# A change to a kernel

A Trainium2 kernel in Tile. Each change is traced through the code before it is run; then its result is given, and at the end why.

## The inputs

From the reference program:

~~~python
D_MODEL = 2048
BATCH = 1
SEQ = 512
DEPTH = 2
N_MIXERS = 2
N_SSD_LAYERS = (DEPTH + 1) // 2
N_SB_LAYERS = DEPTH // 2
PLE_DIM = 256
SSD_EXPAND = 2
SSD_D_INNER = SSD_EXPAND * D_MODEL
SSD_HEAD_DIM = 64
SSD_N_HEADS = SSD_D_INNER // SSD_HEAD_DIM
SSD_N_GROUPS = 8
SSD_HEADS_PER_GROUP = SSD_N_HEADS // SSD_N_GROUPS
SSD_D_STATE = 128
SSD_D_CONV = 4
SSD_CHUNK = 128
SSD_CONV_DIM = SSD_D_INNER + 2 * SSD_N_GROUPS * SSD_D_STATE
SSD_IN_DIM = SSD_D_INNER + SSD_CONV_DIM + SSD_N_HEADS
SB_HEAD_DIM = 128
SB_N_HEADS = D_MODEL // SB_HEAD_DIM
SB_WIDTH = SB_N_HEADS * SB_HEAD_DIM
SB_QBLOCK = 128
NORM_EPS = 1e-6
GATED_NORM_EPS = 1e-5
kernel_name = "ssd_stickbreaking_interleaved_ple"
_drawn_inputs = setup_inputs
def setup_inputs(seed: int = 0) -> dict:
    key = jax.random.key(seed)
    ks = jax.random.split(key, 24)
    f32 = jnp.float32
    nrm = lambda k, shape, sc: jax.random.normal(k, shape, f32) * sc
    dt0 = jnp.exp(jax.random.uniform(ks[7], (N_SSD_LAYERS, SSD_N_HEADS), f32)
                  * (math.log(0.1) - math.log(0.001)) + math.log(0.001))
    return {
        "x": nrm(ks[0], (BATCH, SEQ, D_MODEL), 1.0),
        "p": nrm(ks[1], (DEPTH, BATCH, SEQ, PLE_DIM), 1.0),
        "norm_w": 1.0 + nrm(ks[2], (DEPTH, D_MODEL), 0.02),
        "ssd_in_w": nrm(ks[3], (N_SSD_LAYERS, D_MODEL, SSD_IN_DIM), D_MODEL ** -0.5),
        "ssd_conv_w": nrm(ks[4], (N_SSD_LAYERS, SSD_D_CONV, SSD_CONV_DIM), SSD_D_CONV ** -0.5),
        "ssd_conv_b": nrm(ks[5], (N_SSD_LAYERS, SSD_CONV_DIM), 0.02),
        "ssd_dt_bias": dt0 + jnp.log(-jnp.expm1(-dt0)),
        "ssd_a_log": jnp.log(jax.random.uniform(ks[8], (N_SSD_LAYERS, SSD_N_HEADS), f32, 1.0, 16.0)),
        "ssd_d": 1.0 + nrm(ks[9], (N_SSD_LAYERS, SSD_N_HEADS), 0.02),
        "ssd_gnorm_w": 1.0 + nrm(ks[10], (N_SSD_LAYERS, SSD_D_INNER), 0.02),
        "ssd_out_w": nrm(ks[11], (N_SSD_LAYERS, SSD_D_INNER, D_MODEL), SSD_D_INNER ** -0.5),
        "sb_in_w": nrm(ks[12], (N_SB_LAYERS, D_MODEL, 4 * SB_WIDTH), D_MODEL ** -0.5),
        "sb_qn_w": 1.0 + nrm(ks[13], (N_SB_LAYERS, SB_HEAD_DIM), 0.02),
        "sb_kn_w": 1.0 + nrm(ks[14], (N_SB_LAYERS, SB_HEAD_DIM), 0.02),
        "sb_out_w": nrm(ks[15], (N_SB_LAYERS, SB_WIDTH, D_MODEL), SB_WIDTH ** -0.5),
        "ple_norm_w": 1.0 + nrm(ks[16], (DEPTH, D_MODEL), 0.02),
        "ple_gate_w": nrm(ks[17], (DEPTH, D_MODEL, D_MODEL), D_MODEL ** -0.5),
        "ple_proj_w": nrm(ks[18], (DEPTH, PLE_DIM, D_MODEL), 0.5 * PLE_DIM ** -0.5),
    }
def setup_inputs(seed=0):
    import zlib
    import numpy as np
    out = dict(_drawn_inputs(seed))
    spreads = {}
    factors = {'ssd_conv_b': 2.789,
     'ssd_d': 5.352,
     'ssd_gnorm_w': 4.082,
     'sb_qn_w': 8.0,
     'sb_kn_w': 8.0,
     'ple_norm_w': 8.0}
    for name, (base, spread) in spreads.items():
        noise = np.random.default_rng([zlib.crc32(name.encode()), seed]).standard_normal(out[name].shape)
        drawn = base * np.exp(spread * noise) if base else spread * noise
        out[name] = __import__('jax').numpy.asarray(drawn.astype(out[name].dtype))
    for name, factor in factors.items():
        out[name] = (out[name] * factor).astype(out[name].dtype)
    return out
~~~

## The kernel

This version passes the check below. Parts that the changes do not touch are left out, as marked.

~~~python
from contextlib import ExitStack
import numpy as np
import concourse.bass as bass
import concourse.tile as tile
from concourse import mybir
from concourse._compat import with_exitstack
F32 = mybir.dt.float32
F32R = mybir.dt.float32r
AF = mybir.ActivationFunctionType
ALU = mybir.AluOpType
PSUM = bass.MemoryType.PSUM
DRAM = bass.MemoryType.DRAM
P = 128
T = 512
D = 2048
KT = D // P
NG = 8
HG = 8
NH = 64
NC = 4
AH = 16
EARLY = 5
EARLY_SB = 8
LN_SET = "natural_log_exp_and_others"
class Flow:
    def __init__(self, tc):
        self.tc, self.t, self.prev, self.jobs = tc, 0.0, None, []
    def _queue(self, ins, us):
        if self.prev is not None:
            self.tc.add_manual_dep(
                ins.ins,
                self.prev,
                mybir.DependencyInfo(mybir.DependencyClass.NoSync, mybir.DependencyReason.DATA),
                reason="order",
            )
        self.prev = ins.ins.name
        self.t += us
    def mm(self, out, lhsT, rhs, start=True, stop=True):
        n = int(np.prod(rhs.shape[1:]))
        rows = n if rhs.dtype == F32R else 4 * n
        self._queue(self.tc.nc.tensor.matmul(out, lhsT, rhs, start=start, stop=stop), rows / 2370.0)
    def transpose(self, out, src, ident):
        self._queue(self.tc.nc.tensor.transpose(out, src, ident), 0.22)
    def spawn(self, job):
        entry = [self.t, job]
        self.jobs.append(entry)
        self._run(entry)
    def _run(self, entry):
        while entry[0] <= self.t:
            try:
                entry[0] = self.t + next(entry[1])
            except StopIteration:
                self.jobs.remove(entry)
                return
    def poll(self):
        for entry in list(self.jobs):
            self._run(entry)
    def drain(self):
        while self.jobs:
            self.t = max(self.t, min(e[0] for e in self.jobs))
            self.poll()
@with_exitstack
def trunk(
    ctx: ExitStack, tc: tile.TileContext, xT, pT, vecs, hvecs, consts, w_dt, w_in, w_out, w_sb, w_v, w_sbo, w_gate, w_ple, out
):
    nc = tc.nc
    V, S, G = nc.vector, nc.scalar, nc.gpsimd
    fl = Flow(tc)
    cpool = ctx.enter_context(tc.tile_pool(name="cpool", bufs=1))
    act = ctx.enter_context(tc.tile_pool(name="act", bufs=1))
    wp = ctx.enter_context(tc.tile_pool(name="wp", bufs=3))
    rp = ctx.enter_context(tc.tile_pool(name="rp", bufs=1))
    mmp = ctx.enter_context(tc.tile_pool(name="mmp", bufs=4, space=PSUM))
    pxp = ctx.enter_context(tc.tile_pool(name="pxp", bufs=4, space=PSUM))
    dram = ctx.enter_context(tc.tile_pool(name="dram", bufs=1, space=DRAM))
    y_d = dram.tile([32 * P, T], F32, name="y_d")
    o_d = dram.tile([AH * P, T], F32, name="o_d")
    ac_d = dram.tile([NH, T], F32, name="ac_d")
    h_d = dram.tile([EARLY * P, T], F32, name="h_d")
    def px(name="px"):
        return pxp.tile([P, T], F32, tag="px", name=name)
    S.preload_act_table_set("exp_and_others")
    cst = cpool.tile([P, 4, P], F32, name="cst")
    vec = cpool.tile([P, 410], F32, name="vec")
    hv = cpool.tile([NH, 2], F32, name="hv")
    nc.sync.dma_start(vec, vecs)
    ident, tri, up, ones = cst[:, 0, :], cst[:, 1, :], cst[:, 2, :], cst[:, 3, :]
    cstr = cpool.tile([P, 4, P], F32R, name="cstr")
    up_r, low_r, r128, r512 = (cstr[:, i, :] for i in range(4))
    nw = [vec[:, 0:16], vec[:, 16:32]]
    plw = [vec[:, 32:48], vec[:, 48:64]]
    gnw = vec[:, 64:96]
    dsk = vec[:, 96:128]
# ... lines 94 to 96 left out
    eps6 = cpool.tile([P, 2], F32, name="eps6")
    V.memset(eps6[:, 0:1], 1e-6)
    V.memset(eps6[:, 1:2], 1e-5)
    onesd = cpool.tile([P, P], F32, name="onesd")
    V.memset(onesd, 1.0 / D)
    def block(src, offset=4000):
        with tc.high_priority(offset=offset):
            raw = wp.tile([P, 8, P], F32, tag="raw", name="raw", bufs=2)
            nc.sync.dma_start(raw, src)
            wh = wp.tile([P, 8, P], F32R, tag="wh", name="wh")
            S.copy(wh, raw)
            wl = wp.tile([P, 8, P], F32R, tag="wl", name="wl")
            V.tensor_tensor(wl, raw, wh.bitcast(F32), op=ALU.subtract)
        return wh, wl
    def split(dst_h, dst_l, src, scale=None):
        if scale is None:
            S.copy(dst_h, src)
            V.tensor_tensor(dst_l, src, dst_h.bitcast(F32), op=ALU.subtract)
        else:
            S.activation(dst_h, src, AF.Copy, scale=scale)
            V.scalar_tensor_tensor(dst_l, src, scale, dst_h.bitcast(F32), op0=ALU.mult, op1=ALU.subtract)
    def act_tiles(k):
        return (
            act.tile([P, T], F32R, tag=f"ah{k}", name=f"ah{k}"),
            act.tile([P, T], F32R, tag=f"al{k}", name=f"al{k}"),
        )
    def staged(pool, tags, src, k0, k1):
        acts = []
        for k in range(k0, k1):
            tag, bufs = tags[k % len(tags)]
            raw = pool.tile([P, T], F32, tag=tag, name="stg", bufs=bufs)
            nc.sync.dma_start(raw, src[k * P : (k + 1) * P, :])
            acts.append(act_tiles(k % KT))
            split(*acts[-1], raw)
        return acts
    def mm3(ps, wh, wl, xh, xl, start=True, stop=True):
        fl.mm(ps, wh, xh, start=start, stop=False)
        fl.mm(ps, wh, xl, start=False, stop=False)
        fl.mm(ps, wl, xh, start=False, stop=stop)
    def mm2(ps, w, xh, xl, start=True, stop=True):
        fl.mm(ps, w, xh, start=start, stop=False)
        fl.mm(ps, w, xl, start=False, stop=stop)
    def unit(src, acts):
        ps = mmp.tile([P, T], F32, tag="mm", name="mm")
        n = len(acts)
        for b in range(n // 8):
            wh, wl = block(src[:, 8 * b : 8 * b + 8, :])
            for k in range(8):
                kk = 8 * b + k
                mm3(ps, wh[:, k, :], wl[:, k, :], acts[kk][0], acts[kk][1], kk == 0, kk == n - 1)
                fl.poll()
        return ps
    def rsqrt(dst, ps, eps):
        a = rp.tile([P, T], F32, tag="rsa", name="rsa")
        S.activation(a, ps, AF.Ln, bias=eps)
        S.activation(dst, a, AF.Exp, scale=-0.5)
        V.tensor_tensor(a, dst, dst, op=ALU.mult)
        V.scalar_tensor_tensor(a, ps, eps, a, op0=ALU.add, op1=ALU.mult)
        V.tensor_scalar(a, a, -0.5, 1.5, op0=ALU.mult, op1=ALU.add)
        V.tensor_tensor(dst, dst, a, op=ALU.mult)
    def act_set(name):
        with tc.high_priority(offset=100000):
            tc.keep_in_program_order(S.preload_act_table_set(name))
    def silu(dst, half, tmp):
        S.activation(tmp, half, AF.Tanh)
        S.activation(tmp, tmp, AF.Identity, bias=1.0)
        G.tensor_tensor(dst, half, tmp, op=ALU.mult)
    def row_scale(rbc, ssq, delay):
        yield delay
        ps = px("px_n")
        fl.mm(ps, onesd, ssq)
        rsqrt(rbc, ps, eps6[:, 0:1])
    def start_row_scale(ssq, delay=5.0):
        rbc = rp.tile([P, T], F32, tag="rbc", name="rbc", bufs=2)
        fl.spawn(row_scale(rbc, ssq, delay))
        return rbc
    with ExitStack() as st:
        sp = st.enter_context(tc.tile_pool(name="sp", bufs=1))
        def tmp(name):
            return sp.tile([P, T], F32, tag="tmp", name=name, bufs=3)
        acts = []
        ssq = rp.tile([P, T], F32, tag="ssq", name="ssq")
        xs_ = []
        for k in range(KT):
            xk = sp.tile([P, T], F32, tag=f"xc{k % 4}", name="xk", bufs=2)
            nc.sync.dma_start(xk, xT[k * P : (k + 1) * P, :])
            xs_.append(xk)
            if k == 0:
                dwh, dwl = block(w_dt, 0)
            elif k == 1:
                bwh, bwl = block(w_in[0][:, 0:8, :], 0)
                nc.sync.dma_start(cst, consts)
                nc.sync.dma_start(hv, hvecs)
            elif k == 6:
                bw2 = block(w_in[0][:, 8:16, :], 0)
            ah, al = act_tiles(k)
            split(ah, al, xk, scale=nw[0][:, k : k + 1])
            acts.append((ah, al))
            if k == 0:
                S.activation(ssq, xk, AF.Square)
            else:
                sq = tmp("sq")
                S.activation(sq, xk, AF.Square)
                (G if k % 2 else V).tensor_tensor(ssq, ssq, sq, op=ALU.add)
        V.tensor_copy(up_r, up)
        V.tensor_copy(low_r, tri)
        V.tensor_scalar(r128, ones, 1.0 / 128.0, None, op0=ALU.mult)
        V.tensor_scalar(r512, ones, 1.0 / 512.0, None, op0=ALU.mult)
        psd = mmp.tile([P, T], F32, tag="mm", name="psd")
        psB = mmp.tile([P, T], F32, tag="mm", name="psB")
# ... lines 207 to 213 left out
        rbc = start_row_scale(ssq, 0.5)
        fl.drain()
        dtt = sp.tile([P, NC, NH], F32, name="dtt")
        adtt = sp.tile([P, NC, NH], F32, name="adtt")
        act_ = sp.tile([P, NC, NH], F32, name="act_")
        dte = sp.tile([P, NC, NH], F32, name="dte")
        cdb = sp.tile([P, NC, NH], F32, name="cdb")
        def dt_job():
            def d_(name, tag):
                return sp.tile([NH, T], F32, tag=tag, name=name)
# ... lines 224 to 238 left out
            na = sp.tile([NH, 1], F32, name="na")
# ... lines 240 to 265 left out
        for i in range(2):
            xr = sp.tile([P, T + 3], F32, name=f"xr{i}")
# ... lines 268 to 270 left out
        def conv(ps, u, dst):
            nonlocal n_conv
            xr = xrs[n_conv % 2]
            n_conv += 1
            V.tensor_tensor(xr[:, 3 : T + 3], ps, rbc, op=ALU.mult)
            cv = tmp("cv")
            S.activation(cv, xr[:, 3 : T + 3], AF.Identity, bias=cb[:, u : u + 1], scale=cw[:, u, 3:4])
            for tap in (2, 1, 0):
                V.scalar_tensor_tensor(cv, xr[:, tap : tap + T], cw[:, u, tap : tap + 1], cv, op0=ALU.mult, op1=ALU.add)
            silu(dst, cv, tmp("sg"))
        def scan(g, BT, CT, xc, zs):
# ... lines 282 to 284 left out
            for c in range(NC):
# ... lines 286 to 288 left out
                xd = sp.tile([P, HG, 64], F32, tag=f"xdt{c}", name=f"xdt{c}")
# ... lines 290 to 296 left out
                if c < NC - 1:
                    w_ = sp.tile([P, HG, 64], F32, tag="xw", name="xw")
                    G.tensor_tensor(w_, xd, dte[:, c, hs].unsqueeze(2).broadcast_to([P, HG, 64]), op=ALU.mult)
                    wh_ = sp.tile([P, T], F32R, tag="xwh", name="xwh")
                    wl_ = sp.tile([P, T], F32R, tag="xwl", name="xwl")
                    split(wh_, wl_, w_.rearrange("p h q -> p (h q)"))
                    xw.append((wh_, wl_))
                if c == 1:
# ... lines 305 to 308 left out
                    scT = sp.tile([P, NC, P], F32, tag="scT", name="scT")
# ... lines 310 to 315 left out
                    Bh = sp.tile([P, (NC - 1) * P], F32R, tag="Bh", name="Bh")
                    Bl = sp.tile([P, (NC - 1) * P], F32R, tag="Bl", name="Bl")
                    split(Bh, Bl, psb[:, : (NC - 1) * P])
                yield 4.0
                if c >= 1:
# ... lines 321 to 324 left out
                    sc = sp.tile([P, HG, 64], F32, tag=f"st{e}", name=f"st{e}")
# ... lines 326 to 333 left out
            sacc = sp.tile([P, T], F32, tag="sacc", name="sacc")
            ys = []
            for i in range(4):
                eA = sp.tile([P, T - P], F32, tag="eA", name="eA", bufs=2)
                Ms = []
                for hh in range(2):
                    h = g * HG + 2 * i + hh
                    ab = sp.tile([P, T], F32, tag="ab", name="ab", bufs=2)
                    nc.sync.dma_start(ab, ac_d[h : h + 1, :].broadcast_to([P, T]))
                    M = sp.tile([P, NC, P], F32, tag="Mt", name="M", bufs=4)
# ... lines 344 to 368 left out
                y = sp.tile([P, T], F32, tag="y", name="y", bufs=2)
                u = 4 * g + i
                V.scalar_tensor_tensor(y, xc[i], dsk[:, u : u + 1], psy, op0=ALU.mult, op1=ALU.add)
                G.tensor_tensor(y[:, P:], y[:, P:], eA, op=ALU.add)
                V.tensor_tensor(zs[i], y, zs[i], op=ALU.mult)
                ys.append(zs[i])
                if i == 0:
                    S.activation(sacc, ys[i], AF.Square)
                else:
                    sq = tmp("sq")
                    S.activation(sq, ys[i], AF.Square)
                    G.tensor_tensor(sacc, sacc, sq, op=ALU.add)
            yield 7.0
            psn = px("px_gn")
            sh = sp.tile([P, T], F32R, tag="Mt", name="sh", bufs=4)
            sl = sp.tile([P, T], F32R, tag="Mt", name="sl", bufs=4)
            split(sh, sl, sacc)
            yield 2.0
            mm2(psn, r512, sh, sl)
            rg = sp.tile([P, T], F32, tag="rg", name="rg")
            rsqrt(rg, psn, eps6[:, 1:2])
            for i in range(4):
                u = 4 * g + i
                V.scalar_tensor_tensor(ys[i], ys[i], gnw[:, u : u + 1], rg, op0=ALU.mult, op1=ALU.mult)
                nc.sync.dma_start(y_d[u * P : (u + 1) * P, :], ys[i])
        for g in range(NG):
            u0, c0 = 10 * g, 6 * g
            BT = sp.tile([P, T], F32, tag="BT", name="BT", bufs=2)
            CT = sp.tile([P, T], F32, tag="CT", name="CT", bufs=2)
            conv(psB if g == 0 else unit(w_in[u0], acts), c0, BT)
            if g == 0:
                fl.spawn(dt_job())
            conv(unit(w_in[u0 + 1], acts), c0 + 1, CT)
            xc = []
            for i in range(4):
                ps = unit(w_in[u0 + 2 + i], acts)
                xi = sp.tile([P, T], F32, tag=f"xc{i}", name=f"xc{i}", bufs=2)
                conv(ps, c0 + 2 + i, xi)
                xc.append(xi)
            zs = [None] * 4
            fl.spawn(scan(g, BT, CT, xc, zs))
            for i in range(4):
                ps = unit(w_in[u0 + 6 + i], acts)
                zi = sp.tile([P, T], F32, tag=f"zs{i}", name=f"zs{i}")
                V.scalar_tensor_tensor(zi, ps, 0.5, rbc, op0=ALU.mult, op1=ALU.mult)
                silu(zi, zi, tmp("sg"))
                zs[i] = zi
        acts = staged(sp, [(f"xc{i}", 2) for i in range(4)], y_d, 0, KT)
        for j in range(EARLY):
            ps = unit(w_out[j][:, :KT, :], acts)
            hx = sp.tile([P, T], F32, tag="BT", name="hx", bufs=2)
            nc.sync.dma_start(hx, xT[j * P : (j + 1) * P, :])
            V.tensor_tensor(hx, ps, hx, op=ALU.add)
            nc.sync.dma_start(h_d[j * P : (j + 1) * P, :], hx)
        fl.drain()
    lp = ctx.enter_context(tc.tile_pool(name="lp", bufs=1, reuse_waits="tile"))
    h = []
    def add_sq(lq, ssq, j):
        if j == 0:
            S.activation(ssq, h[j], AF.Square)
        else:
            sq = lq.tile([P, T], F32, tag="sq2", name="sq2", bufs=2)
            S.activation(sq, h[j], AF.Square)
            G.tensor_tensor(ssq, ssq, sq, op=ALU.add)
    def norm_acts(w):
        acts = []
        for k in range(KT):
            ah, al = act_tiles(k)
            split(ah, al, h[k], scale=w[:, k : k + 1])
            acts.append((ah, al))
        return acts
    def ple(lq, layer, ssq):
        acts = norm_acts(plw[layer])
        rbc = start_row_scale(ssq)
        pr = lq.tile([P, 2, T], F32, tag="pr", name="pr")
        nc.sync.dma_start(pr, pT[layer].rearrange("(k p) t -> p k t", p=P))
        ph = lq.tile([P, 2, T], F32R, tag="ph", name="ph")
        pl = lq.tile([P, 2, T], F32R, tag="pl", name="pl")
        split(ph, pl, pr)
        nssq = rp.tile([P, T], F32, tag="ssq", name="ssq")
        for j in range(KT):
            if j % 4 == 0:
                vh, vl = block(w_ple[layer, j // 4])
            psp = px("px_p")
            for k in range(2):
                kk = 2 * (j % 4) + k
                mm3(psp, vh[:, kk, :], vl[:, kk, :], ph[:, k, :], pl[:, k, :], k == 0, k == 1)
            ps = unit(w_gate[layer, j], acts)
            gt = lq.tile([P, T], F32, tag="gt", name="gt", bufs=2)
            V.tensor_tensor(gt, ps, rbc, op=ALU.mult)
            S.activation(gt, gt, AF.Sigmoid)
            V.tensor_tensor(gt, psp, gt, op=ALU.mult)
            V.tensor_tensor(h[j], h[j], gt, op=ALU.add)
            if layer == 0:
                add_sq(lq, nssq, j)
            else:
                nc.sync.dma_start(out[j * P : (j + 1) * P, :], h[j])
        return nssq
    with ExitStack() as st:
        lq = st.enter_context(tc.tile_pool(name="lq0", bufs=1, reuse_waits="tile"))
        for j in range(KT):
            h.append(lp.tile([P, T], F32, tag=f"h{j}", name=f"h{j}"))
            nc.sync.dma_start(h[j], (h_d if j < EARLY else xT)[j * P : (j + 1) * P, :])
        ssq = rp.tile([P, T], F32, tag="ssq", name="ssq")
        for j in range(EARLY, KT):
            ps = unit(w_out[j][:, :KT, :], acts)
            V.tensor_tensor(h[j], ps, h[j], op=ALU.add)
        acts = staged(lq, [("stg", 4)], y_d, KT, 2 * KT)
        for j in range(KT):
            ps = unit(w_out[j][:, KT:, :], acts)
            V.tensor_tensor(h[j], ps, h[j], op=ALU.add)
            add_sq(lq, ssq, j)
        ssq = ple(lq, 0, ssq)
    with ExitStack() as st:
        ap = st.enter_context(tc.tile_pool(name="ap", bufs=1, reuse_waits="tile"))
        acts = norm_acts(nw[1])
        act_set(LN_SET)
        rbc = start_row_scale(ssq, 12.0)
        qsc = ap.tile([P, 1], F32, name="qsc")
        V.tensor_scalar(qsc, qnw, 1.0 / float(np.sqrt(128.0)), None, op0=ALU.mult)
        rT = ap.tile([P, NC], F32, name="rT")
        def token_scale():
            yield 20.0
            pt = px("px_rt")
            for c in range(NC):
                fl.transpose(pt[:, c * P : (c + 1) * P], rbc[:, c * P : (c + 1) * P], ident)
            V.tensor_copy(rT, pt.rearrange("p (c l) -> p c l", l=P)[:, :, 0])
        fl.spawn(token_scale())
        def values(m):
            pv = [mmp.tile([P, T], F32, tag="mm", name="pv") for _ in range(NC)]
            ws = {}
            steps = [(k, c) for k in range(12) for c in range(NC)] + [(k, c) for c in range(NC) for k in range(12, KT)]
            vh = ap.tile([P, NC - 1, T], F32R, tag="vh", name="vh")
            vl = ap.tile([P, NC - 1, T], F32R, tag="vl", name="vl")
            v3 = ap.tile([P, T], F32, tag="v3", name="v3")
            for k, c in steps:
                if k // 2 not in ws:
                    wh, wl = block(w_v[m][:, k // 2, :].rearrange("p (a b) -> p a b", b=P))
                    ws[k // 2] = tuple(w.rearrange("p a b -> p (a b)").rearrange("p (k n) -> p k n", n=T) for w in (wh, wl))
                wh, wl = ws[k // 2]
                cs = slice(c * P, (c + 1) * P)
                xh, xl = acts[k][0][:, cs], acts[k][1][:, cs]
                fl.mm(pv[c], xh, wh[:, k % 2, :], start=k == 0, stop=False)
                fl.mm(pv[c], xl, wh[:, k % 2, :], start=False, stop=False)
                fl.mm(pv[c], xh, wl[:, k % 2, :], start=False, stop=k == KT - 1)
                fl.poll()
                if k == KT - 1:
                    if c < NC - 1:
                        split(vh[:, c, :], vl[:, c, :], pv[c], scale=rT[:, c : c + 1])
                    else:
                        V.tensor_scalar(v3, pv[c], rT[:, c : c + 1], None, op0=ALU.mult)
            return vh, vl, v3
        def normed(ps, w, tag, done):
            q = ap.tile([P, T], F32, tag="qs", name="qs", bufs=2)
            V.tensor_tensor(q, ps, rbc, op=ALU.mult)
            sq = ap.tile([P, T], F32, tag="e", name="sq3", bufs=2)
            S.activation(sq, q, AF.Square)
            sh = ap.tile([P, T], F32R, tag="sqh", name="sqh")
            sl = ap.tile([P, T], F32R, tag="sql", name="sql")
            split(sh, sl, sq)
            yield 5.0
            pn = px("px_qn")
            mm2(pn, r128, sh, sl)
            r = rp.tile([P, T], F32, tag="rsb", name="rq")
            rsqrt(r, pn, eps6[:, 0:1])
            V.scalar_tensor_tensor(q, q, w, r, op0=ALU.mult, op1=ALU.mult)
            qh = ap.tile([P, T], F32R, tag=tag + "h", name=tag + "h")
            ql = ap.tile([P, T], F32R, tag=tag + "l", name=tag + "l")
            split(qh, ql, q)
            done[tag] = (q, qh, ql)
        def attend(hd, done, vals):
# ... lines 540 to 547 left out
            def scores(i):
# ... lines 549 to 555 left out
                e = ap.tile([P, T], F32, tag="e", name="e", bufs=2)[:, :n]
# ... lines 557 to 559 left out
                lb = ap.tile([P, n], F32, tag=f"lb{i}", name=f"lb{i}")
                V.scalar_tensor_tensor(lb, pz, 0.0, e, op0=ALU.min, op1=ALU.subtract)
                lm = ap.tile([P, T], F32, tag="lm", name="lm", bufs=2)[:, :n]
# ... lines 563 to 568 left out
                if i < NC - 1:
                    V.tensor_tensor(lm[:, P:], lm[:, P:], A[i + 1][2], op=ALU.add)
                    ah = ap.tile([P, n], F32R, tag=f"lmh{i}", name=f"lmh{i}")
                    al = ap.tile([P, n], F32R, tag=f"lml{i}", name=f"lml{i}")
                    split(ah, al, lm)
                    A[i] = (ah, al, lm)
                else:
                    A[i] = (None, None, lm)
            def rest(i):
                n = T - i * P
                pr = px("px_r")[:, :n]
# ... lines 580 to 595 left out
            def split_att(i):
                n = T - i * P
                th = ap.tile([P, n], F32R, tag=f"lmh{i}", name=f"th{i}")
                tl = ap.tile([P, n], F32R, tag=f"lml{i}", name=f"tl{i}")
                split(th, tl, att[i])
                att[i] = (th, tl)
            scores(3)
            yield 2.5
            scores(2)
            yield 4.0
            rest(3)
            scores(1)
            yield 5.0
            rest(2)
            scores(0)
            yield 5.0
            rest(1)
            split_att(2)
            yield 4.0
            rest(0)
            split_att(1)
            split_att(0)
            yield 6.0
            while "g" not in done:
                yield 1.0
            gs = done["g"]
            po = px("px_av")
            hs = slice((hd % 4) * P, (hd % 4 + 1) * P)
            for i in range(NC - 1):
                mm3(po[:, i * P :], vh[:, i, hs], vl[:, i, hs], att[i][0], att[i][1], i == 0, False)
            fl.mm(po[:, (NC - 1) * P :], v3[:, hs], att[NC - 1], False, True)
            V.tensor_tensor(gs, po, gs, op=ALU.mult)
            nc.sync.dma_start(o_d[hd * P : (hd + 1) * P, :], gs)
        for hd in range(AH):
            if hd % 4 == 0:
                vals = values(hd // 4)
            done = {}
            fl.spawn(normed(unit(w_sb[3 * hd], acts), qsc, "qn", done))
            fl.spawn(normed(unit(w_sb[3 * hd + 1], acts), knw, "kn", done))
            fl.spawn(attend(hd, done, vals))
            ps = unit(w_sb[3 * hd + 2], acts)
            gs = ap.tile([P, T], F32, tag="gs", name="gs", bufs=2)
            V.tensor_tensor(gs, ps, rbc, op=ALU.mult)
            S.activation(gs, gs, AF.Silu)
            act_set(LN_SET)
            done["g"] = gs
        half = staged(ap, [("stg", 3)], o_d, 0, 8)
        for j in range(EARLY_SB):
            ps = unit(w_sbo[j][:, :8, :], half)
            V.tensor_tensor(h[j], ps, h[j], op=ALU.add)
        fl.drain()
    with ExitStack() as st:
        lq = st.enter_context(tc.tile_pool(name="lq1", bufs=1, reuse_waits="tile"))
        acts = half + staged(lq, [("stg", 4)], o_d, 8, KT)
        ssq = rp.tile([P, T], F32, tag="ssq", name="ssq")
        for j in range(KT):
            early = j < EARLY_SB
            ps = unit(w_sbo[j][:, 8:, :] if early else w_sbo[j], acts[8:] if early else acts)
            V.tensor_tensor(h[j], ps, h[j], op=ALU.add)
            add_sq(lq, ssq, j)
        ple(lq, 1, ssq)
        fl.drain()
_OUT = ((D, T), "float32")
def _units(w, cols):
    k = w.shape[0] // P
    return np.ascontiguousarray(w[:, cols].reshape(k, P, -1, P).transpose(2, 1, 0, 3))
def _layout(i):
    def cols(v, n):
        return v.reshape(n, P).T
    di, gn = 4096, 1024
    in_w = i["ssd_in_w"][0]
    order, corder = [], []
    for g in range(NG):
        b, c, x = di + di + g * P, di + di + gn + g * P, di + g * 512
        order += list(range(b, b + P)) + list(range(c, c + P)) + list(range(x, x + 512))
        order += list(range(g * 512, g * 512 + 512))
        corder += list(range(b - di, b - di + P)) + list(range(c - di, c - di + P)) + list(range(x - di, x - di + 512))
    order, corder = np.array(order), np.array(corder)
    sb = np.array([s * D + hd * P + d for hd in range(AH) for s in (0, 1, 3) for d in range(P)])
    wv = i["sb_in_w"][0][:, 2 * D : 3 * D].reshape(KT, P, 4, T).transpose(2, 1, 0, 3).reshape(4, P, 8, 8 * P)
    w_dt = in_w[:, di + 6144 :].reshape(KT, P, NH).transpose(1, 0, 2).reshape(P, 8, P)
    cw = i["ssd_conv_w"][0][:, corder].reshape(4, 48, P).transpose(2, 1, 0).reshape(P, 192)
    vecs = [
        cols(i["norm_w"][0], 16), cols(i["norm_w"][1], 16), cols(i["ple_norm_w"][0], 16), cols(i["ple_norm_w"][1], 16),
        cols(i["ssd_gnorm_w"][0], 32), cols(np.repeat(i["ssd_d"][0], 64), 32),
        cols(i["ssd_conv_b"][0][corder], 48), cw,
        i["sb_qn_w"][0][:, None], i["sb_kn_w"][0][:, None], np.zeros((P, 40), np.float32),
    ]
    q = np.arange(P)
    consts = np.stack(
        [q[:, None] == q[None], q[:, None] <= q[None], q[:, None] > q[None], np.ones((P, P), bool)], axis=1
    ).astype(np.float32)
    ple = i["ple_proj_w"].reshape(2, 2, P, 4, 4, P).transpose(0, 3, 2, 4, 1, 5).reshape(2, 4, P, 8, P)
    arrays = {
        "xT": i["x"][0].T, "pT": i["p"][:, 0].transpose(0, 2, 1), "vecs": np.concatenate(vecs, axis=1),
        "hvecs": np.stack([i["ssd_dt_bias"][0], i["ssd_a_log"][0]], axis=1), "consts": consts,
        "w_dt": w_dt, "w_in": _units(in_w, order), "w_out": _units(i["ssd_out_w"][0], slice(None)),
        "w_sb": _units(i["sb_in_w"][0], sb), "w_v": wv, "w_sbo": _units(i["sb_out_w"][0], slice(None)),
        "w_gate": np.stack([_units(i["ple_gate_w"][n], slice(None)) for n in range(2)]), "w_ple": ple,
    }
    return {k: np.ascontiguousarray(v) for k, v in arrays.items()}
def kernel(**inputs):
    import concourse.bacc as _bacc
    from concourse.bass_utils import run_bass_kernel_spmd as _run
    laid = _layout({k: np.asarray(v) for k, v in inputs.items()})
    nc = _bacc.Bacc("TRN2", target_bir_lowering=False, num_devices=1)
    arrays, args = {}, []
    for name, a in laid.items():
        arrays[f"in_{name}"] = a
        args.append(nc.dram_tensor(f"in_{name}", a.shape, mybir.dt.from_np(a.dtype), kind="ExternalInput").ap())
    args.append(nc.dram_tensor("out_0", _OUT[0], F32, kind="ExternalOutput").ap())
    with tile.TileContext(nc) as tc:
        trunk(tc, *args)
    r = _run(nc, [arrays], core_ids=[0])
    return np.ascontiguousarray(r.results[0]["out_0"].T)[None]
~~~

## The check

Each version is built for the chip and then run in the instruction-level simulator with its race detector on. The run must end, and the outputs must be finite and agree with the reference within bounds. A version can fail by a data race, a semaphore race, a deadlock, NaN or inf, wrong values, a read of memory that it has not written, or a refusal by the build. The simulator fills memory that was never written with NaN and refuses most reads of bytes that still belong to an earlier tile. Tile gives a tile its slot at its first write; tiles of one tag take their slots in the order in which the code first writes them, while other ready work may be reordered; a deadlock over slots is found when the kernel is built.

## Change 1, to the kernel above

~~~diff
--- before.py
+++ after.py
@@ -12,6 +12,7 @@
 DRAM = bass.MemoryType.DRAM
 P = 128
 T = 512
+H = T // 2
 D = 2048
 KT = D // P
 NG = 8
@@ -19,7 +20,8 @@
 NH = 64
 NC = 4
 AH = 16
-EARLY = 5
+EARLY = 6
+SP = 4
 EARLY_SB = 8
 LN_SET = "natural_log_exp_and_others"
 class Flow:
@@ -35,10 +37,10 @@
             )
         self.prev = ins.ins.name
         self.t += us
-    def mm(self, out, lhsT, rhs, start=True, stop=True):
+    def mm(self, out, lhsT, rhs, start=True, stop=True, **kw):
         n = int(np.prod(rhs.shape[1:]))
         rows = n if rhs.dtype == F32R else 4 * n
-        self._queue(self.tc.nc.tensor.matmul(out, lhsT, rhs, start=start, stop=stop), rows / 2370.0)
+        self._queue(self.tc.nc.tensor.matmul(out, lhsT, rhs, start=start, stop=stop, **kw), rows / 2370.0)
     def transpose(self, out, src, ident):
         self._queue(self.tc.nc.tensor.transpose(out, src, ident), 0.22)
     def spawn(self, job):
@@ -61,7 +63,7 @@
             self.poll()
 @with_exitstack
 def trunk(
-    ctx: ExitStack, tc: tile.TileContext, xT, pT, vecs, hvecs, consts, w_dt, w_in, w_out, w_sb, w_v, w_sbo, w_gate, w_ple, out
+    ctx: ExitStack, tc: tile.TileContext, xT, pT, vecs, hvecs, consts, w_dt, w_in, w_oe, w_op, w_sb, w_v, w_se, w_sp, w_gate, w_ple, out
 ):
     nc = tc.nc
     V, S, G = nc.vector, nc.scalar, nc.gpsimd
@@ -101,7 +103,7 @@
     V.memset(onesd, 1.0 / D)
     def block(src, offset=4000):
         with tc.high_priority(offset=offset):
-            raw = wp.tile([P, 8, P], F32, tag="raw", name="raw", bufs=2)
+            raw = wp.tile([P, 16, P], F32, tag="raw", name="raw", bufs=2)[:, :8, :]
             nc.sync.dma_start(raw, src)
             wh = wp.tile([P, 8, P], F32R, tag="wh", name="wh")
             S.copy(wh, raw)
@@ -146,6 +148,85 @@
                 mm3(ps, wh[:, k, :], wl[:, k, :], acts[kk][0], acts[kk][1], kk == 0, kk == n - 1)
                 fl.poll()
         return ps
+    def wforms(src):
+        with tc.high_priority(offset=4000):
+            F = wp.tile([P, 8, 2, P], F32, tag="raw", name="raw", bufs=2)
+            nc.sync.dma_start(F.rearrange("p (a b) g m -> p a b (g m)", b=2)[:, :, 0, :], src)
+            V.tensor_tensor(F[:, 1], F[:, 0], F[:, 2], op=ALU.subtract)
+            V.tensor_tensor(
+                F[:, 2:6].rearrange("p (a b) g m -> p a b (g m)", b=2)[:, :, 1, :],
+                F[:, 4].rearrange("p g m -> p (g m)").unsqueeze(1).broadcast_to([P, 2, 2 * P]),
+                F[:, 0:2].rearrange("p a g m -> p a (g m)"),
+                op=ALU.add,
+            )
+            V.tensor_tensor(F[:, 7], F[:, 6], F[:, 5], op=ALU.subtract)
+            out = []
+            for tag, a, b, pool in (("", 1, 5, wp), ("3", 5, 8, wq)):
+                wh = pool.tile([P, 2 * (b - a), P], F32R, tag="wh" + tag, name="wh")
+                wl = pool.tile([P, 2 * (b - a), P], F32R, tag="wl" + tag, name="wl")
+                raw = F[:, a:b].rearrange("p a g m -> p (a g) m")
+                S.copy(wh, raw)
+                V.tensor_tensor(wl, raw, wh.bitcast(F32), op=ALU.subtract)
+                out += [(wh, wl, 2 * i) for i in range(b - a)]
+        return out
+    def xforms(raw, i, acts):
+        for q in range(2):
+            split(*acts[2 * i + q], raw[:, 2 * q : 2 * q + 2].rearrange("p a t -> p (a t)"))
+        V.tensor_tensor(
+            raw[:, 4:6], raw[:, 0:1].broadcast_to([P, 2, H]), raw[:, 1:3], op=ALU.subtract
+        )
+        V.tensor_tensor(raw[:, 6], raw[:, 2], raw[:, 4], op=ALU.subtract)
+        V.tensor_tensor(raw[:, 7], raw[:, 3], raw[:, 6], op=ALU.subtract)
+        th = tp.tile([P, 4, H], F32R, tag=f"th{i}", name=f"th{i}")
+        tl = tp.tile([P, 4, H], F32R, tag=f"tl{i}", name=f"tl{i}")
+        split(th, tl, raw[:, 4:8])
+        return th, tl
+    def pair(src, acts, forms, k0, rest, emit, xy=None):
+        xy = xy or (mmp, "mm")
+        Z, W = (mmp.tile([P, 2, H], F32, tag="mm", name="mm") for _ in range(2))
+        X, Y = (xy[0].tile([P, 2, H], F32, tag=xy[1], name="mm") for _ in range(2))
+        begun = set()
+        def seven(bank, half, w, g, xh, xl):
+            wh, wl, i = w
+            for a, b in ((wh, xh), (wh, xl), (wl, xh)):
+                fl.mm(bank[:, half], a[:, i + g, :], b, start=bank.name not in begun, stop=False, skip_group_check=True)
+                begun.add(bank.name)
+        for b in range(len(forms) // 2):
+            S3, A11, S1, A22, S2, A12, S4 = wforms(src[:, b, :].rearrange("p (a n) -> p a n", a=4))
+            for n in range(7):
+                for g in range(2):
+                    i = 2 * b + g
+                    (ah, al), (bh, bl) = acts[k0 + 2 * i], acts[k0 + 2 * i + 1]
+                    th, tl = forms[i]
+                    lo, hi = slice(0, H), slice(H, T)
+                    seven(*(
+                        (Z, 1, A11, g, ah[:, hi], al[:, hi]),
+                        (W, 1, S3, g, th[:, 1], tl[:, 1]),
+                        (W, 0, S1, g, th[:, 0], tl[:, 0]),
+                        (Z, 0, S2, g, th[:, 2], tl[:, 2]),
+                        (X, 1, A12, g, bh[:, hi], bl[:, hi]),
+                        (X, 0, S4, g, bh[:, lo], bl[:, lo]),
+                        (Y, 1, A22, g, th[:, 3], tl[:, 3]),
+                    )[n])
+                fl.poll()
+        E = tp.tile([P, 4, H], F32, tag="E", name="E")
+        S.copy(E[:, 1], Z[:, 1])
+        U2 = tp.tile([P, H], F32, tag="U2", name="U2")
+        V.tensor_tensor(U2, Z[:, 0], E[:, 1], op=ALU.add)
+        V.tensor_tensor(E[:, 0:4:3], W, U2.unsqueeze(1).broadcast_to([P, 2, H]), op=ALU.add)
+        V.tensor_tensor(E[:, 2], W[:, 0], E[:, 3], op=ALU.add)
+        for o, ps in ((0, X), (1, Y)):
+            flat = ps.rearrange("p a t -> p (a t)")
+            for b in range(len(rest) // 8):
+                wh, wl = block(src[:, len(forms) // 2 + o + b, :].rearrange("p (k n) -> p k n", n=P))
+                for k in range(8):
+                    xh, xl = acts[rest[8 * b + k]]
+                    for a, x in ((wh, xh), (wh, xl), (wl, xh)):
+                        fl.mm(flat, a[:, k, :], x, start=False, stop=False, skip_group_check=True)
+                    fl.poll()
+            e = E[:, 2 * o : 2 * o + 2].rearrange("p a t -> p (a t)")
+            V.tensor_tensor(e, flat, e, op=ALU.add)
+            emit(o, e)
     def rsqrt(dst, ps, eps):
         a = rp.tile([P, T], F32, tag="rsa", name="rsa")
         S.activation(a, ps, AF.Ln, bias=eps)
@@ -415,7 +496,7 @@
                 zs[i] = zi
         acts = staged(sp, [(f"xc{i}", 2) for i in range(4)], y_d, 0, KT)
         for j in range(EARLY):
-            ps = unit(w_out[j][:, :KT, :], acts)
+            ps = unit(w_oe[j], acts)
             hx = sp.tile([P, T], F32, tag="BT", name="hx", bufs=2)
             nc.sync.dma_start(hx, xT[j * P : (j + 1) * P, :])
             V.tensor_tensor(hx, ps, hx, op=ALU.add)
@@ -430,54 +511,89 @@
             sq = lq.tile([P, T], F32, tag="sq2", name="sq2", bufs=2)
             S.activation(sq, h[j], AF.Square)
             G.tensor_tensor(ssq, ssq, sq, op=ALU.add)
-    def norm_acts(w):
+    def norm_acts(w, k0=0):
         acts = []
-        for k in range(KT):
+        for k in range(k0, KT):
             ah, al = act_tiles(k)
             split(ah, al, h[k], scale=w[:, k : k + 1])
             acts.append((ah, al))
         return acts
+    def raw_forms():
+        return tp.tile([P, 8, H], F32, tag="U", name="U")
+    def staged_forms(src, k0, k1):
+        acts, forms = [act_tiles(k % KT) for k in range(k0, k1)], []
+        for i in range((k1 - k0) // 2):
+            U = raw_forms()
+            for q in range(2):
+                k = k0 + 2 * i + q
+                nc.sync.dma_start(U[:, 2 * q : 2 * q + 2].rearrange("p a t -> p (a t)"), src[k * P : (k + 1) * P, :])
+            forms.append(xforms(U, i, acts))
+        return acts, forms
+    def add_h(ssq=None, lq=None, j0=0):
+        def emit(o, e):
+            j = j0 + o
+            V.tensor_tensor(h[j], h[j], e, op=ALU.add)
+            if ssq is not None:
+                add_sq(lq, ssq, j)
+        return emit
     def ple(lq, layer, ssq):
-        acts = norm_acts(plw[layer])
+        w = plw[layer]
+        acts, forms = [act_tiles(k) for k in range(2 * SP)], []
+        for i in range(SP):
+            U = raw_forms()
+            for q in range(2):
+                k = 2 * i + q
+                S.activation(
+                    U[:, 2 * q : 2 * q + 2].rearrange("p a t -> p (a t)"), h[k], AF.Copy, scale=w[:, k : k + 1]
+                )
+            forms.append(xforms(U, i, acts))
+        acts += norm_acts(w, 2 * SP)
         rbc = start_row_scale(ssq)
-        pr = lq.tile([P, 2, T], F32, tag="pr", name="pr")
-        nc.sync.dma_start(pr, pT[layer].rearrange("(k p) t -> p k t", p=P))
         ph = lq.tile([P, 2, T], F32R, tag="ph", name="ph")
         pl = lq.tile([P, 2, T], F32R, tag="pl", name="pl")
-        split(ph, pl, pr)
+        for k in range(2):
+            pr = lq.tile([P, T], F32, tag="sq2", name="pr", bufs=2)
+            nc.sync.dma_start(pr, pT[layer][k * P : (k + 1) * P, :])
+            split(ph[:, k, :], pl[:, k, :], pr)
         nssq = rp.tile([P, T], F32, tag="ssq", name="ssq")
-        for j in range(KT):
-            if j % 4 == 0:
-                vh, vl = block(w_ple[layer, j // 4])
-            psp = px("px_p")
-            for k in range(2):
-                kk = 2 * (j % 4) + k
-                mm3(psp, vh[:, kk, :], vl[:, kk, :], ph[:, k, :], pl[:, k, :], k == 0, k == 1)
-            ps = unit(w_gate[layer, j], acts)
-            gt = lq.tile([P, T], F32, tag="gt", name="gt", bufs=2)
-            V.tensor_tensor(gt, ps, rbc, op=ALU.mult)
-            S.activation(gt, gt, AF.Sigmoid)
-            V.tensor_tensor(gt, psp, gt, op=ALU.mult)
-            V.tensor_tensor(h[j], h[j], gt, op=ALU.add)
-            if layer == 0:
-                add_sq(lq, nssq, j)
-            else:
-                nc.sync.dma_start(out[j * P : (j + 1) * P, :], h[j])
+        for jj in range(KT // 2):
+            psps = []
+            for o in range(2):
+                j = 2 * jj + o
+                if j % 4 == 0:
+                    vh, vl = block(w_ple[layer, j // 4])
+                psp = px("px_p")
+                for k in range(2):
+                    kk = 2 * (j % 4) + k
+                    mm3(psp, vh[:, kk, :], vl[:, kk, :], ph[:, k, :], pl[:, k, :], k == 0, k == 1)
+                psps.append(psp)
+            def emit(o, e):
+                j = 2 * jj + o
+                V.tensor_tensor(e, e, rbc, op=ALU.mult)
+                S.activation(e, e, AF.Sigmoid)
+                V.tensor_tensor(e, psps[o], e, op=ALU.mult)
+                V.tensor_tensor(h[j], h[j], e, op=ALU.add)
+                if layer == 0:
+                    add_sq(lq, nssq, j)
+                else:
+                    nc.sync.dma_start(out[j * P : (j + 1) * P, :], h[j])
+            pair(w_gate[layer, jj], acts, forms, 0, range(2 * SP, KT), emit)
         return nssq
     with ExitStack() as st:
+        wq = st.enter_context(tc.tile_pool(name="wq0", bufs=2, reuse_waits="tile"))
+        tp = st.enter_context(tc.tile_pool(name="tp0", bufs=1, reuse_waits="tile"))
         lq = st.enter_context(tc.tile_pool(name="lq0", bufs=1, reuse_waits="tile"))
         for j in range(KT):
             h.append(lp.tile([P, T], F32, tag=f"h{j}", name=f"h{j}"))
             nc.sync.dma_start(h[j], (h_d if j < EARLY else xT)[j * P : (j + 1) * P, :])
         ssq = rp.tile([P, T], F32, tag="ssq", name="ssq")
         for j in range(EARLY, KT):
-            ps = unit(w_out[j][:, :KT, :], acts)
+            ps = unit(w_oe[j], acts)
             V.tensor_tensor(h[j], ps, h[j], op=ALU.add)
-        acts = staged(lq, [("stg", 4)], y_d, KT, 2 * KT)
-        for j in range(KT):
-            ps = unit(w_out[j][:, KT:, :], acts)
-            V.tensor_tensor(h[j], ps, h[j], op=ALU.add)
-            add_sq(lq, ssq, j)
+        acts, forms = staged_forms(y_d, KT, KT + 2 * SP)
+        acts += staged(lq, [("sq2", 2)], y_d, KT + 2 * SP, 2 * KT)
+        for j in range(0, KT, 2):
+            pair(w_op[j // 2], acts, forms, 0, range(2 * SP, KT), add_h(ssq, lq, j), (pxp, "px"))
         ssq = ple(lq, 0, ssq)
     with ExitStack() as st:
         ap = st.enter_context(tc.tile_pool(name="ap", bufs=1, reuse_waits="tile"))
@@ -641,24 +757,36 @@
             done["g"] = gs
         half = staged(ap, [("stg", 3)], o_d, 0, 8)
         for j in range(EARLY_SB):
-            ps = unit(w_sbo[j][:, :8, :], half)
+            ps = unit(w_se[j], half)
             V.tensor_tensor(h[j], ps, h[j], op=ALU.add)
         fl.drain()
     with ExitStack() as st:
+        wq = st.enter_context(tc.tile_pool(name="wq1", bufs=2, reuse_waits="tile"))
+        tp = st.enter_context(tc.tile_pool(name="tp1", bufs=1, reuse_waits="tile"))
         lq = st.enter_context(tc.tile_pool(name="lq1", bufs=1, reuse_waits="tile"))
-        acts = half + staged(lq, [("stg", 4)], o_d, 8, KT)
+        acts, forms = staged_forms(o_d, 8, KT)
+        acts = half + acts
         ssq = rp.tile([P, T], F32, tag="ssq", name="ssq")
-        for j in range(KT):
-            early = j < EARLY_SB
-            ps = unit(w_sbo[j][:, 8:, :] if early else w_sbo[j], acts[8:] if early else acts)
-            V.tensor_tensor(h[j], ps, h[j], op=ALU.add)
-            add_sq(lq, ssq, j)
+        for j in range(0, KT, 2):
+            pair(
+                w_sp[j // 2], acts, forms, 8, () if j < EARLY_SB else range(8), add_h(ssq, lq, j), (pxp, "px")
+            )
         ple(lq, 1, ssq)
         fl.drain()
 _OUT = ((D, T), "float32")
 def _units(w, cols):
     k = w.shape[0] // P
     return np.ascontiguousarray(w[:, cols].reshape(k, P, -1, P).transpose(2, 1, 0, 3))
+def _pairs(w, strassen, rest):
+    u = _units(w, slice(None))
+    a, b = u[0::2], u[1::2]
+    blocks = []
+    for k in range(0, len(strassen), 4):
+        ka, kb = strassen[k : k + 4 : 2], strassen[k + 1 : k + 4 : 2]
+        blocks.append(np.concatenate([b[:, :, ka], a[:, :, ka], b[:, :, kb], a[:, :, kb]], axis=2))
+    for k in range(0, len(rest), 8):
+        blocks += [a[:, :, rest[k : k + 8]], b[:, :, rest[k : k + 8]]]
+    return np.ascontiguousarray(np.stack([x.reshape(x.shape[0], P, 8 * P) for x in blocks], axis=2))
 def _layout(i):
     def cols(v, n):
         return v.reshape(n, P).T
@@ -689,16 +817,19 @@
     arrays = {
         "xT": i["x"][0].T, "pT": i["p"][:, 0].transpose(0, 2, 1), "vecs": np.concatenate(vecs, axis=1),
         "hvecs": np.stack([i["ssd_dt_bias"][0], i["ssd_a_log"][0]], axis=1), "consts": consts,
-        "w_dt": w_dt, "w_in": _units(in_w, order), "w_out": _units(i["ssd_out_w"][0], slice(None)),
-        "w_sb": _units(i["sb_in_w"][0], sb), "w_v": wv, "w_sbo": _units(i["sb_out_w"][0], slice(None)),
-        "w_gate": np.stack([_units(i["ple_gate_w"][n], slice(None)) for n in range(2)]), "w_ple": ple,
+        "w_dt": w_dt, "w_in": _units(in_w, order), "w_oe": _units(i["ssd_out_w"][0][:D], slice(None)),
+        "w_op": _pairs(i["ssd_out_w"][0][D:], list(range(2 * SP)), list(range(2 * SP, KT))),
+        "w_sb": _units(i["sb_in_w"][0], sb), "w_v": wv, "w_se": _units(i["sb_out_w"][0][: 8 * P, : EARLY_SB * P], slice(None)),
+        "w_sp": _pairs(i["sb_out_w"][0], list(range(8, KT)), list(range(8))),
+        "w_gate": np.stack([_pairs(i["ple_gate_w"][n], list(range(2 * SP)), list(range(2 * SP, KT))) for n in range(2)]),
+        "w_ple": ple,
     }
     return {k: np.ascontiguousarray(v) for k, v in arrays.items()}
 def kernel(**inputs):
     import concourse.bacc as _bacc
     from concourse.bass_utils import run_bass_kernel_spmd as _run
     laid = _layout({k: np.asarray(v) for k, v in inputs.items()})
-    nc = _bacc.Bacc("TRN2", target_bir_lowering=False, num_devices=1)
+    nc = _bacc.Bacc("TRN2", target_bir_lowering=False, num_devices=1, dynamic_dma_scratch_size=1024)
     arrays, args = {}, []
     for name, a in laid.items():
         arrays[f"in_{name}"] = a
~~~

### Trace

1. The diff, hunk by hunk.
- Constants: `H = 256`, `EARLY = 6` (so `h_d` has 6 blocks), `SP = 4`.
- `fl.mm` forwards `**kw`. The signature swaps `w_out`/`w_sbo` for `w_oe, w_op, w_se, w_sp`.
- `block`: tag `raw` grows to `[P, 16, P]` (8 KiB, 2 slots), sliced to 8.
- New `wforms` (tags `raw`, `wh`, `wl`, `wh3`, `wl3`), `xforms` (`th{i}`, `tl{i}`), and `pair` (four PSUM tiles Z, W, X, Y, plus `E` and `U2`).
- The early loop reads `w_oe`. `norm_acts` takes `k0`. New `raw_forms`, `staged_forms`, `add_h`.
- `ple` works on output pairs, and `pr` moves to tag `sq2`.
- Both late scopes open `wq` and `tp`. The `w_sp` loop passes an empty `rest` for `j < 8`.
- Host: `_pairs`, new arrays, DMA scratch 1024.

2. Weight forms. `_pairs` concatenates `b ka, a ka, b kb, a kb`, and the DMA places them in F slots 0, 2, 4, 6. So F0=A21, F2=A11, F4=A22, F6=A12.
- F1 = F0−F2 = −S3, with S3 = A11−A21.
- The broadcast add writes slots 3 and 5: F3 = A22+A21 = S1 and F5 = A22+F1 = S2.
- F7 = A12−S2 = S4.

The slices 1:5 and 5:8 yield F1, F2, F3, F4, F5, F6, F7, which matches the unpack `S3, A11, S1, A22, S2, A12, S4`. Every source slot is written first.

3. Input forms. U0..U3 are a-lo, a-hi, b-lo, b-hi. U4 = a-lo−a-hi, U5 = a-lo−b-lo, U6 = b-lo−U4, U7 = b-hi−U6. With hi taken as the first column, these are T1, −T3, T2, −T4. The negative signs of S3 and T3 cancel.

4. Products. Z1=P1, W1=P7, W0=P5, Z0=P6, X1=P2, X0=P3, Y1=−P4. Then E1=P1, U2=P1+P6, E0=U2+P5, E3=U2+P7, E2=P5+E3.
- Output 0 is `E[0:2] + X`: lo = U2+P5+P3, hi = P1+P2.
- Output 1 is `E[2:4] + Y`: hi = U2+P7−P4, lo = U2+P7+P5 plus whatever is in Y's half 0.

The algebra needs zero or the rest products in that half. Each instruction has one PSUM input at most, as the Trainium skill's PSUM page requires. None of this is on GpSimd.

5. Written bits. Y's first matmul goes to `bank[:, 1]` with `start=True`. The Trainium skill's PSUM page says this clears the bits of the whole 2 KiB bank and leaves the data outside the output alone. Does a flat `start=False` matmul then mix? With `rest` of 8, `flat` covers columns 0..511. Columns 0..255 have clear bits and are overwritten, while 256..511 accumulate. In `w_op` (j=0, 6, 14) and in `ple`, `rest` is `range(8, 16)`, so one block per output fills Y's half 0. Those calls are complete, with block index 2+o out of 4.

6. What of `begun`, keyed on `bank.name`? All four tiles are given `name="mm"`. If the names are made distinct, each bank starts once. If they are not, only Z starts, and W, X, Y add onto old bits. The printed lines do not decide this, so the verdict does not rest on it.

7. Space in the first late scope, per partition with small tiles padded:
- Constants: 2048+1664+32+2048+32+512 = 6336.
- `act`: 65536. `wp`: 16384+12288+12288 = 40960.
- `rp`: ssq 2048, rsa 2048, rbc 4096, rsb 2048 = 10240.
- `lp`: 32768. `wq`: 4×3072 = 12288.
- `tp`: 8×4096+8192+4096+1024 = 46080.
- `lq`: sq2 4096, ph 4096, pl 4096 = 12288.

The total is 226496. The limit is about 228,200 (near 229376−1024), if the scratch argument is bytes per partition; about 1,700 remain. Lines 94 to 96 are left out, and the visible uses there look like views of `vec`. The space closes narrowly. In the earlier scopes `raw` adds 8192 while the scratch cut returns 15360.

8. PSUM slots. In `w_op`, Z and W take `mm` while X and Y take `px`, and each pair frees all four through its evacuations. In `ple`, two `px_p` tiles live in `px` until `emit`, the four banks use `mm`, and `row_scale` needs one more `px`: three of four. The tail reads of Z, W, X and Y wait on no later slot of their own tag. No cycle appears. The next pair's first Z matmul waits for the E and U2 reads, which precede it.

9. SBUF tags. `staged_forms` creates the act tiles early, but they are first written in `xforms`, in k order. `U` has one slot: trip 1 loads after trip 0's split of `raw[:, 4:8]`. `pr` and the staged tiles share `sq2` at 2 KiB. `y_d` and `o_d` are Tile DRAM tiles whose writes precede these loads. `h_d` at j=5 is written by the early loop and read with `j < EARLY`.

10. `w_sp` indices. `acts = half + acts` has 16 entries. With `k0 = 8`, i = 0..3 uses 8+2i and 9+2i, up to 15. The host list `range(8, KT)` uses the same k order. For j=8..14, `rest = range(8)` uses blocks 2 and 3 with acts 0..7, so Y's half 0 is filled.

11. The same loop at j=0, 2, 4, 6. Here `rest = ()`, so `len(rest) // 8` is 0 and no flat matmul is issued. Who then writes `Y[:, 0]`? The seven tuples name Z1, W1, W0, Z0, X1, X0, Y1. Both trips of b, all n and both g repeat them, 12 matmuls into `Y[:, 1]` and none into `Y[:, 0]`. No memset touches Y. Yet for o=1 `V.tensor_tensor(e, flat, e, op=ALU.add)` reads all 512 columns. Columns 0..255 (1024 bytes of the bank, on 128 partitions) were never written under this tile. They hold what the earlier `px` tile left, since `start=True` clears bits and not data. X has both halves written and is safe.

12. Weighing. The Winograd algebra, host order, space and slots hold on the printed lines. The name question in step 6 is open. The fault in step 11 depends on no schedule: at the first `w_sp` pair VectorE reads half a PSUM bank its tile never wrote. The simulator should refuse that read as an earlier tile's bytes; if it were allowed, stale values would enter `h[1]`. The forecast is a read of unwritten or foreign memory.

Verdict before the run: it reads memory that it has not written, or goes out of bounds (chance of passing: 7 in 100).

### Result

The version read memory that it had not written, or went out of bounds.

~~~text
RuntimeError: Attempt to read data for psum tensor mm_19908 (id: 582) accessed memory that's potentially conflicting with
  - px_r_19637 (line 83, id: 572)
~~~

## Trying a fix

Step 11 found this: `mm_19908` (id 582) is the Y tile of the first `w_sp` pair, whose columns 0 to 255 no matmul writes. They still belong to the slot's earlier tile, `px_r_19637` (line 83, id 572). The add must skip them when `rest` is empty.

~~~diff
--- before.py
+++ after.py
@@ -226,5 +226,6 @@
                     fl.poll()
             e = E[:, 2 * o : 2 * o + 2].rearrange("p a t -> p (a t)")
-            V.tensor_tensor(e, flat, e, op=ALU.add)
+            c0 = 0 if o == 0 or len(rest) > 0 else H
+            V.tensor_tensor(e[:, c0:], flat[:, c0:], e[:, c0:], op=ALU.add)
             emit(o, e)
     def rsqrt(dst, ps, eps):
~~~

For the four pairs with empty `rest`, output 1 now adds only `Y[:, 1]` to `E[:, 3]`. `E[:, 2]` already holds U2+P7+P5, so its sum is complete. X keeps its full add, and calls with `rest` are unchanged. No tile or byte is added. The remaining risk is what the stopped run hid: the rest of the `w_sp` loop, `ple` for layer 1, and the final values against the bounds, with the `bank.name` question of step 6. Chance of passing: 82 in 100.

The patched version passed the check.

The run confirms that the upper-half add for an empty `rest` closes the fault, and that nothing it had hidden fails the check; the patched version was not run on a chip. It cures the fault and gives up nothing: the change stays whole, no order is added, and the code shows no other place to mend. That the tile is Y of the first `w_sp` pair, stated as fact, does not follow from the message alone: all four early pairs leave that half unwritten.

## Why change 1 failed

The rule comes from the check's statement and the message: for most reads, a tile may be read only where it has itself been written, since other bytes of its slot may still belong to an earlier tile. The Trainium skill's PSUM page adds that `first_mm` clears bits, not data, so `start=True` on the other half puts no zeros there.

Before the change `unit` protected this loop: each matmul of an early output wrote all 512 columns of its bank, the first with `kk == 0` as start, so the full-width add read only written columns.

By that page a chip would add leftover PSUM data into the lower halves of `h[1]`, `h[3]`, `h[5]` and `h[7]` (not run), so the harm is real.

The trace in hindsight. Step 11 decided it, prepared by step 4, which asked what stands in Y's half 0. Its count of 12 matmuls and 1024 bytes recounts correctly. One statement is too wide, in step 8: "The next pair's first Z matmul waits for the E and U2 reads". That holds in `ple`, where four tiles per pair fill the four `mm` slots; in the `w_op` and `w_sp` loops a pair takes two of the four, so the next Z gets another slot. The space sum of step 7 recounts to 226496, but rested partly on the left-out lines 94 to 96. The pass of the patched version, with `begun` and the space unchanged, settles steps 6 and 7 for this check; the numbered name in the message also points to distinct names. Step 12 named no certain second fault, and none showed.

To carry over. When a shared helper fills part of a PSUM bank only through an optional accumulation loop, run it for the call with an empty list and compare the columns written with those the evacuation reads; `start=True` on one half does not zero the other.
